# A change to a kernel

A Trainium2 kernel in Tile. Each change is traced through the code before it is run; then its result is given, and at the end why.

## The inputs

From the reference program:

~~~python
D_MODEL = 1024
BATCH = 1
SEQ = 512
DEPTH = 2
GRID_W = 64
CTX_LEN = 256
N_MIXERS = 3
DN_ALPHA = (2 * DEPTH) ** 0.25
DN_BETA = (8 * DEPTH) ** -0.25
LN_EPS = 1e-5
RK_HEAD = 64
RK_HEADS = D_MODEL // RK_HEAD
RK_DECAY_LORA = 64
RK_ICLR_LORA = 64
RK_GATE_LORA = 128
RK_DECAY_SCALE = math.exp(-0.5)
RK_GN_EPS = 64e-5
POOL_WINDOWS = (2, 4, 8, 16)
POOL_GROUP = D_MODEL // len(POOL_WINDOWS)
GDN_HEAD = 128
GDN_HEADS = D_MODEL // GDN_HEAD
GDN_CONV = 4
GDN_CHUNK = 64
GDN_NORM_EPS = 1e-6
GDN_IN = 4 * D_MODEL + 4 * GDN_HEADS
D_FF = 2816
N_EXPERTS = 8
TOP_K = 2
D_FF_EXPERT = 1408
N_RWKV_LAYERS = len(range(0, DEPTH, N_MIXERS))
N_POOL_LAYERS = len(range(1, DEPTH, N_MIXERS))
N_GDN_LAYERS = len(range(2, DEPTH, N_MIXERS))
N_DENSE_LAYERS = len(range(0, DEPTH, 2))
N_MOE_LAYERS = len(range(1, DEPTH, 2))
DEPTH_2 = 1
GLA_HEADS = 4
GLA_VAL_WIDTH = D_MODEL // 2
GLA_DV = GLA_VAL_WIDTH // GLA_HEADS
GLA_DK = GLA_DV // 2
GLA_KEY_WIDTH = GLA_HEADS * GLA_DK
def setup_inputs(seed=0):
    out = dict(first_inputs(seed))
    for name, value in second_inputs(seed + 1).items():
        if name != "x":
            out[name + "_2"] = value
    return out
def setup_inputs(seed=0):
    import zlib
    import numpy as np
    out = dict(_drawn_inputs(seed))
    spreads = {}
    factors = {'ctx': 2.813,
     'c_ctx': 2.87,
     'rk_lnx_b': 4.004,
     'moe_router_b': 3.148,
     'gla_norm_w_2': 9.849,
     'router_group_b_2': 12.626,
     'router_expert_b_2': 13.763,
     'final_norm_w_2': 8.029,
     'rk_k_k': 3.644,
     'norm2_w_2': 3.794}
    for name, (base, spread) in spreads.items():
        noise = np.random.default_rng([zlib.crc32(name.encode()), seed]).standard_normal(out[name].shape)
        drawn = base * np.exp(spread * noise) if base else spread * noise
        out[name] = jnp.asarray(drawn.astype(out[name].dtype))
    for name, factor in factors.items():
        out[name] = (out[name] * factor).astype(out[name].dtype)
    return out
~~~

## The kernel

This version passes the check below. Parts that the changes do not touch are left out, as marked.

~~~python
import itertools
import math
from contextlib import ExitStack
import numpy as np
import concourse.bass as bass
import concourse.tile as tile
from concourse import mybir
F32 = mybir.dt.float32
F32R = mybir.dt.float32r
I32 = mybir.dt.int32
AF = mybir.ActivationFunctionType
OP = mybir.AluOpType
# ... lines 13 to 15 left out
D = 1024
KB = 8
T = 512
NT = 4
TC = 256
TA = T + TC
DN_ALPHA = 4.0 ** 0.25
# ... lines 23 to 25 left out
class K:
# ... lines 27 to 44 left out
    def weights(self, ctx, bufs=3, side=None):
        self.wp = ctx.enter_context(self.tc.tile_pool(reuse_waits="tile", name="wraw", bufs=bufs, side=side))
    def wload(self, src, shape, queue=None):
        w = self.wp.tile(shape, F32, name="wraw")
        (queue or self.nc.sync).dma_start(out=w, in_=src)
        return w
    def split(self, raw, shape, pool=None, name="w", bufs=None, step=None, eng=None, later=False):
        return self.split_into([pool.tile(shape, F32R, name=name + n, bufs=bufs) for n in ("hi", "lo")], raw, step, eng,
                               later)
    def split_into(self, parts, raw, step=None, eng=None, later=False):
        nc = self.nc
        hi, lo = parts
        n = raw.shape[1]
        step = step or n
        for i in range(0, n, step):
            c = slice(i, i + step)
            t = nc.scalar.activation(hi[:, c], raw[:, c], AF.Copy)
            if later:
                self.tc.keep_in_program_order(t)
            (eng or nc.vector).tensor_tensor(out=lo[:, c], in0=raw[:, c], in1=hi[:, c].bitcast(F32), op=OP.subtract)
        return hi, lo
    def mm3(self, ps, l, r, start, stop, later=False):
        nc = self.nc
        t = nc.tensor.matmul(ps, lhsT=l[0], rhs=r[0], start=start, stop=False)
        if later:
            self.tc.keep_in_program_order(t)
        nc.tensor.matmul(ps, lhsT=l[0], rhs=r[1], start=False, stop=False)
        nc.tensor.matmul(ps, lhsT=l[1], rhs=r[0], start=False, stop=stop)
    def rstd(self, var, n, eps):
# ... lines 74 to 76 left out
        nc.scalar.activation(s, var, AF.Sqrt, scale=1.0 / n, bias=self.eps[eps])
# ... lines 78 to 81 left out
        t = self.sm.tile(shape, F32, name="rs_t")
        if shape[1:] == [1]:
            nc.vector.tensor_scalar(out=t, in0=r, scalar1=r, scalar2=v, op0=OP.mult, op1=OP.mult)
        else:
            nc.vector.tensor_tensor(out=t, in0=r, in1=r, op=OP.mult)
            nc.vector.tensor_tensor(out=t, in0=t, in1=v, op=OP.mult)
# ... lines 88 to 95 stand in the diff
FB = DFF // 128
class Affine:
    def __init__(self, k, cols, g, b):
        self.k, self.cols, self.src = k, cols, (g, b)
    def fold(self, pool, sc, sh=None):
        nc = self.k.nc
        g, b = self.cols
        sc2 = pool.tile([128, KB], F32, name="fsc")
        nc.vector.tensor_tensor(out=sc2, in0=g, in1=sc, op=OP.mult)
        if sh is None:
            return sc2
        sh2 = pool.tile([128, KB], F32, name="fsh")
# ... lines 108 to 116 stand in the diff
                if later:
                    k.tc.keep_in_program_order(t)
    def apply(self, x, out=None, eng=None, later=False):
        out, eng = x if out is None else out, eng or self.k.nc.vector
        t = eng.tensor_tensor(out=out, in0=x, in1=self.rows[0], op=OP.mult)
        if later:
            self.k.tc.keep_in_program_order(t)
        eng.tensor_tensor(out=out, in0=out, in1=self.rows[1], op=OP.add)
    def after(self, room, x, s):
        m, r = moments(self.k, room, x, s)
# ... lines 127 to 134 left out
def moments(k, room, x, s):
# ... lines 136 to 140 left out
    nc.scalar.activation(room(), x, AF.Square, bias=m, accum_out=v)
    return m, k.rstd(v, D, LN_EPS)
def normalise(k, room, x, s):
    m, r = moments(k, room, x, s)
    k.nc.vector.tensor_scalar(out=x, in0=x, scalar1=m, scalar2=r, op0=OP.add, op1=OP.mult)
def rms_out(k, x, w, out):
    nc = k.nc
    for xi, t in zip(x, out):
# ... lines 149 to 152 left out
def to_cm(k, pp, pool, x, scale, bias):
    nc = k.nc
    hi, lo = (pool.tile([128, KB, T], F32R, name="h" + n) for n in ("hi", "lo"))
    for tb in (2, 3, 1, 0):
        tok = slice(tb * 128, tb * 128 + 128)
        for kb in range(0, KB, 4):
# ... lines 159 to 162 left out
            for j in range(4):
                nc.scalar.activation(t[:, j], ps[:, j], AF.Identity, scale=scale[:, kb + j:kb + j + 1],
                                     bias=bias[:, kb + j:kb + j + 1])
            nc.vector.tensor_copy(out=hi[:, kb:kb + 4, tok], in_=t)
            nc.vector.tensor_tensor(out=lo[:, kb:kb + 4, tok], in0=t, in1=hi[:, kb:kb + 4, tok].bitcast(F32),
                                    op=OP.subtract)
    return hi, lo
def ffn(k, z, left, x, aff, sc, sh, gt, w1, w3, w2, aside, then):
    nc, tc = k.nc, k.tc
    with ExitStack() as ctx:
        hpool = ctx.enter_context(tc.tile_pool(reuse_waits="tile", name="ffn_h", bufs=1, side="right"))
        sc, sh = aff.fold(hpool, sc, sh)
        with tc.tile_pool(reuse_waits="tile", name="ffn_tp", bufs=2, space=PSUM) as pp:
            h = to_cm(k, pp, hpool, z, sc, sh)
        for tb in (2, 3, 1, 0):
            nc.scalar.activation(x[tb], z[tb], AF.Copy)
        left.close()
        wp = ctx.enter_context(tc.tile_pool(reuse_waits="tile", name="ffn_w", bufs=2))
# ... lines 181 to 184 left out
        steps = (None for a in aside for _ in a(lambda: pool.tile([128, D], F32, name="row", bufs=2),
                                                lambda: pa.tile([128, 512], F32, name="aside")))
        hid = {}
        def up(fb):
            ps = []
            for w in (w1, w3):
                src = w[:, fb * 128:(fb + 1) * 128].rearrange("(kb p) f -> p kb f", p=128)
                raw = k.wload(src, [128, KB, 128])
                s = k.split(raw, [128, KB, 128], pool=wp)
# ... lines 194 to 196 left out
                ps.append(p)
# ... lines 198 to 200 left out
            hi = pool.tile([128, T], F32R, name="hid", bufs=15)
            lo = pool.tile([128, T], F32R, name="hil", bufs=15)
# ... lines 203 to 205 left out
        def down(g, half, tbs, meanwhile):
            ps = {tb: po.tile([128, 512], F32, name="down") for tb in tbs}
            for f0 in range(0, GF, 2):
                n = min(2, GF - f0)
                src = w2[(g * GF + f0) * 128:(g * GF + f0 + n) * 128, half * 512:half * 512 + 512].rearrange(
# ... lines 211 to 215 left out
                for f, tb in order:
                    tok = slice(tb * 128, tb * 128 + 128)
                    hi, lo = hid[g * GF + f0 + f]
# ... lines 219 to 222 left out
        GF = FB // NG
# ... lines 224 to 238 left out
        for _ in steps:
            pass
        steps = iter(())
        then.begin(pool, lambda: [pool.tile([128, T], F32R, name=n, bufs=15) for n in ("hid", "hil")],
# ... lines 243 to 255 left out
        for _ in steps:
# ... lines 257 to 280 left out
def top2(k, pool, keep, l):
# ... lines 282 to 304 left out
    ex = pool.tile([128, NT], F32, name="t2_ex")
# ... lines 306 to 312 left out
class Lists:
    def __init__(self, k, pool, keep, masks, E, tag, hot_tile, blocks=4, rows=128):
# ... lines 315 to 323 left out
        self.dst, self.src = (keep.tile([128, 4, E], I32, name=n) for n in ("d_dst", "d_src"))
        self.sf = [keep.tile([128, NT], F32, name=f"d_sf{i}") for i in range(2)]
        with tc.tile_pool(reuse_waits="tile", name=tag + "dps", bufs=1, space=PSUM) as pp:
# ... lines 327 to 340 left out
        self.slot = pool.tile([128, n * 128], F32, name="slot")
        self.k.nc.gpsimd.iota(self.slot, pattern=[[1, n * 128]], base=0, channel_multiplier=0,
                              allow_small_or_imprecise_dtypes=True)
    def make(self, pool, pp, hot_tile, b0, b1, rows=128):
        k, nc, E, n = self.k, self.k.nc, self.E, b1 - b0
        w = (n - 1) * 128 + rows
        pd = [pp.tile([128, n, E], F32, name=f"d_pd{i}") for i in range(2)]
        for i in range(2):
            hot = hot_tile([128, NT, w])
            for tb in range(NT):
                nc.vector.tensor_scalar(out=hot[:, tb], in0=self.slot[:, b0 * 128:b0 * 128 + w],
# ... lines 352 to 358 left out
        nc.scalar.activation(f, pd[0][:rows], AF.Copy, bias=2.0 * T)
        nc.vector.tensor_tensor(out=f, in0=f, in1=pd[1][:rows], op=OP.add)
        nc.vector.tensor_scalar(out=t, in0=f, scalar1=float(T), scalar2=-float(T), op0=OP.is_ge, op1=OP.mult)
        nc.vector.tensor_tensor(out=self.src[:rows, b0:b1], in0=f, in1=t, op=OP.add)
        nc.vector.tensor_copy(out=self.dst[:rows, b0:b1], in_=f)
    def others(self, b0):
        tc = self.k.tc
        with tc.tile_pool(reuse_waits="tile", name="d_o", bufs=2) as pool, \
                tc.tile_pool(reuse_waits="tile", name="d_op", bufs=1, space=PSUM) as pp:
            self.slots(pool, 4)
            self.make(pool, pp, lambda sh: pool.tile(sh, F32R, name="hot"), b0, 4)
# ... lines 370 to 374 left out
def gather_rows(k, out, rows, idx):
    return k.nc.gpsimd.indirect_dma_start(out=out, out_offset=None, in_=rows,
                                          in_offset=bass.IndirectOffsetOnAxis(ap=idx, axis=0))
# ... lines 378 to 380 left out
def experts(k, ctx, tag, E, NF, xrows, yrows, dst, src, cnt, w1, w3, w2, variants, most, least=0, sums=None):
    nc, tc = k.nc, k.tc
    NFB = NF // 128
    S = 64
    n = -(-NFB // 3)
    widths = [128 * (NFB // n + (i < NFB % n)) for i in range(n)]
    WD = max(widths)
    FH = -(-NFB // 2)
    ahead = sums is not None
    spare = sums and list(sums.x)
    pg = ctx.enter_context(tc.tile_pool(reuse_waits="tile", name=tag + "g", bufs=2, space=PSUM))
    wp = ctx.enter_context(tc.tile_pool(reuse_waits="tile", name=tag + "w", bufs=3))
    hp = ctx.enter_context(tc.tile_pool(reuse_waits="tile", name=tag + "h", bufs=2))
    two = hp.tile([128, S], F32, name="two", bufs=1)
    nc.vector.tensor_tensor(out=two, in0=k.ident[:, 0:S], in1=k.ident[:, S:2 * S], op=OP.add)
    turn = [0, 0]
    def load(src, shape):
        i = turn[0]
        turn[0] += 1
        if i % 5 < 2:
            raw = hp.tile(shape, F32, name=f"raw{turn[1]}", bufs=2)
            nc.sync.dma_start(out=raw, in_=src)
            return raw
        return k.wload(src, shape)
    def parts(src, shape):
        i = turn[0]
        raw = load(src, shape)
        name, bufs = (f"w{turn[1]}", 1) if i % 4 == 0 else ("w", None)
        out = [wp.tile(shape, F32R, name=name + q, bufs=bufs) for q in ("hi", "lo")]
        return k.split_into(out, raw, 1 if i == 0 else None)
    def room(i):
        return hp.tile([128, KB, 256], F32, name=f"xf{i}", bufs=1)
    def places(i):
        r = spare[0:2] if spare else two_rows()
        return r, room(i), spare[2:4] if spare else r, sums and hp.tile([128, 2], F32, name=f"share{i}", bufs=1)
    def two_rows():
        r = room(1).rearrange("p (a b) t -> p a (b t)", a=2)
        return [r[:, i] for i in range(2)]
    def fetch(e, b0, rx):
# ... lines 420 to 426 stand in the diff
            tok = slice(i * 128, i * 128 + 128)
            for q in range(2):
                ps = pg.tile([128, 4, 128], F32, name="tp")
                for j in range(4):
                    kb = q * 4 + j
                    t = nc.tensor.transpose(ps[:, j], r[:, kb * 128:(kb + 1) * 128], k.ident)
                    if later and j == 0:
                        tc.keep_in_program_order(t)
                if sums is None:
                    nc.scalar.activation(rx[1][:, q * 4:q * 4 + 4, tok], ps, AF.Copy)
                else:
                    for j in range(4):
                        kb = q * 4 + j
                        nc.scalar.activation(rx[1][:, kb, tok], ps[:, j], AF.Identity, scale=sums.cols[0][:, kb:kb + 1],
                                             bias=sums.cols[1][:, kb:kb + 1])
# ... lines 442 to 454 left out
    def row_out(out, ps, c, share, on_act):
        if sums:
            r = ps.shape[0]
            nc.vector.scalar_tensor_tensor(out=out, in0=ps, scalar=share[0:r], in1=sums.gt[0:r, c], op0=OP.mult,
                                           op1=OP.mult)
        elif on_act:
            nc.scalar.activation(out, ps, AF.Copy)
        else:
            nc.vector.tensor_copy(out=out, in_=ps)
    class Rows:
        def __init__(self, e, b0, tiles):
            self.e, self.b0, self.tiles = e, b0, tiles
        def __call__(self, i, c):
            return self.tiles[i][:, c]
        def done(self, q, c, sizes):
            if q == 3:
                for i, r in enumerate(sizes):
                    at = (slice(0, r), self.b0 + i, slice(self.e, self.e + 1))
                    if sums:
                        scatter_rows(k, yrows, self.tiles[i][0:r], sums.at[at], compute_op=OP.add)
                    else:
                        scatter_rows(k, yrows, self.tiles[i][0:r], dst[at])
    class LastRows:
        def __init__(self):
            self.now, self.left = {}, None
        def __call__(self, i, c):
            name, bufs = ("silu", 3) if i else (f"gu{c.start // 256 % 2}", 1)
            self.now[i] = hp.tile([128, WD], F32, name=name, bufs=bufs)[:, :256]
            return self.now[i]
        def done(self, q, c, sizes):
            ys = [self.now[i][0:r] for i, r in enumerate(sizes)]
            if self.left:
                self.left()
            self.left = lambda: sums.take(q, c, ys, lambda: pg.tile([128, 2, 256], F32, name="up", bufs=4))
            if q == 3:
                self.left()
    def results(e, b0, rx):
        return LastRows() if sums and e == E - 1 and b0 == 0 else Rows(e, b0, rx[2])
    def whole_weights(e, b0, N, rx, nxt):
        xf = rx[1]
        hid = hp.tile([128, NFB, N], F32, name="hs")
        c0 = 0
        for ci, n in enumerate(widths):
            f0, nf = c0 // 128, n // 128
            ps = []
            for w in (w1, w3):
                ws = w_in(w, e, c0, n, load)
# ... lines 502 to 506 left out
                ps.append(p)
# ... lines 508 to 547 left out
    def body(e, b0, units, rx, nxt):
# ... lines 549 to 554 left out
        for i, half in pieces:
# ... lines 556 to 559 left out
            hs.append(hp.tile([128, NFB, S] if units == 1 else [128, NFB, 2, n], F32 if units == 1 else F32R, name="hs"))
        c0 = 0
        for ci, n in enumerate(widths):
            acts = []
            for i, w in enumerate((w1, w3)):
                ws = w_in(w, e, c0, n, parts)
                for (b, half), x, h in zip(pieces, xs, hs):
# ... lines 567 to 570 left out
                    if half:
# ... lines 572 to 577 left out
                        pt = [pg.tile([128, nf, S], F32, name="tp") for _ in range(2)]
                        for q, t in enumerate((acts.pop(0), g)):
# ... lines 580 to 584 left out
                        else:
                            a = hp.tile([128, WD // 128, S], F32, name="silu", bufs=3)[:, :nf]
# ... lines 587 to 590 left out
                    else:
                        if i == 0:
                            s = hp.tile([128, WD], F32, name="silu", bufs=3)[:, :n]
                            nc.scalar.activation(s, ps, AF.Silu)
                            acts.append(s)
                            continue
                        s = acts.pop(0)
# ... lines 598 to 601 left out
                    nc.scalar.activation(h[:, f0:f0 + nf, 0], a, AF.Copy)
                    nc.vector.tensor_tensor(out=h[:, f0:f0 + nf, 1], in0=a, in1=h[:, f0:f0 + nf, 0].bitcast(F32),
                                            op=OP.subtract)
# ... lines 605 to 607 left out
        ys = results(e, b0, rx)
        if units == 1:
            narrow_out(e, hs[0], ys, sums and rx[3][:, 0:1])
            return
        for q in range(4):
            c = slice(q * 256, q * 256 + 256)
            ws = w_out(e, c, parts)
            for (b, half), h in zip(pieces, hs):
                y = ys(b, c)
                share = sums and rx[3][:, b:b + 1]
# ... lines 618 to 620 left out
                if half:
                    t = hp.tile([S, 256], F32, name="yl", bufs=1)
                    nc.scalar.activation(t, ps[S:2 * S], AF.Copy)
                    nc.vector.tensor_tensor(out=t, in0=ps[0:S], in1=t, op=OP.add)
                    row_out(y[0:S], t, c, share, True)
                else:
                    row_out(y, ps, c, share, q < 3)
# ... lines 628 to 631 left out
    def choose(e, rv, b0, vs, rx, rn):
        if len(vs) == 1:
            if rn:
                fetch(e + 1, 0, rn)
            elif ahead and not b0:
                if vs[0] == 4:
                    rest(e, rv, lambda: now(e, 2))
                sums.begin(room(0))
            body(e, b0, vs[0], rx, lambda: prep(rn, True) if rn else None)
            if rn and vs[0] == 4:
                fetch(e, 2, rx)
                prep(rx)
                rest(e, rv, lambda: rx)
            return
        m = (len(vs) - 1) // 2
        with tc.If(rv < b0 * 128 + int(vs[m] * S) + 1) as c:
            choose(e, rv, b0, vs[:m + 1], rx, rn)
        with c.Else():
            choose(e, rv, b0, vs[m + 1:], rx, rn)
    def now(e, b0):
        rx = places(0)
        fetch(e, b0, rx)
        prep(rx)
        return rx
    def rest(e, rv, rx):
# ... lines 657 to 663 stand in the diff
            rx = rn
        return
    for b0 in (0, 2):
        with tc.If(most > 128 * b0):
            for e in range(E):
                rv = count(e)
                with tc.If(rv > (128 * b0 or least)):
                    choose(e, rv, b0, variants, now(e, b0), None)
class Experts64:
    PARTS, RAWS = 3, 3
    def __init__(self, k, ctx, tag, E, w1, w3, w2):
        self.k, self.E, self.w2 = k, E, w2
        tc = k.tc
        self.todo = [w[e].rearrange("(p kb) f -> p (kb f)", p=128)[:, j * 2048:(j + 1) * 2048]
                     for e in range(E) for w in (w1, w3) for j in range(2)]
        self.rp = ctx.enter_context(tc.tile_pool(reuse_waits="tile", name=tag + "r", bufs=1))
        self.wp = ctx.enter_context(tc.tile_pool(reuse_waits="tile", name=tag + "w", bufs=self.PARTS))
        self.hp = ctx.enter_context(tc.tile_pool(reuse_waits="tile", name=tag + "h", bufs=2))
        self.raw, self.parts, self.w2raw, self.n = [], [], {}, 0
        for _ in range(3 + self.RAWS):
            self.load()
        self.load2(0)
    def place(self):
        self.n += 1
        if self.n % (3 + self.RAWS) < 3:
            return self.k.wp.tile([128, 2048], F32, name="wraw")
        return self.rp.tile([128, 2048], F32, name="raw", bufs=self.RAWS)
    def load(self):
        if self.todo:
            raw = self.place()
            self.k.nc.sync.dma_start(out=raw, in_=self.todo.pop(0))
            self.raw.append(raw.rearrange("p (a b) -> p a b", a=4))
    def load2(self, e):
        self.w2raw[e] = []
        for h in range(2):
            raw = self.place() if e == self.E - 1 else self.hp.tile([128, 2 * D], F32, name="w2raw", bufs=3)
            self.k.nc.sync.dma_start(out=raw, in_=self.w2[e].rearrange("(p fb) n -> p (fb n)", p=128)[
                :, h * 2 * D:(h + 1) * 2 * D])
            self.w2raw[e].append(raw.rearrange("p (a n) -> p a n", a=2))
# ... lines 703 to 708 stand in the diff
        return self.parts.pop(0)
    def run(self, ctx, tag, x, p, xrows, yrows, share, dst, src):
        k, hp, E = self.k, self.hp, self.E
        nc, tc = k.nc, k.tc
        NF, S = 512, 64
        NFB = NF // 128
        pg = ctx.enter_context(tc.tile_pool(reuse_waits="tile", name=tag + "g", bufs=1, space=PSUM))
        two = hp.tile([128, S], F32, name="two", bufs=1)
        nc.vector.tensor_tensor(out=two, in0=k.ident[:, 0:S], in1=k.ident[:, S:2 * S], op=OP.add)
        dst2, src2 = (hp.tile([128, E // 2], I32, name=n, bufs=1) for n in ("dst2", "src2"))
        for j in range(2):
            nc.vector.tensor_copy(out=src2[j * S:j * S + S], in_=src[0:S, 0, j:E:2])
        for j in range(2):
            nc.vector.tensor_copy(out=dst2[j * S:j * S + S], in_=dst[0:S, 0, j:E:2])
        R, X, GU, HID, Y = {}, {}, {}, {}, {}
        def fetch(q):
            R[q] = hp.tile([128, D], F32, name="xr")
            gather_rows(k, R[q], xrows, src2[:, q:q + 1])
        def prep(q):
            r = R.pop(q).rearrange("t (p kb) -> t kb p", kb=KB)
            ps = pg.tile([128, KB, 2, S], F32, name="tp")
            for kb in range(KB):
                nc.tensor.transpose(ps[:, kb].rearrange("p a s -> p (a s)"), r[:, kb], k.ident)
            x = hp.tile([128, KB, 2, 2, S], F32R, name="xx")
            for j in range(2):
                nc.scalar.activation(x[:, :, j, 0], ps[:, :, j], AF.Copy)
                nc.vector.tensor_tensor(out=x[:, :, j, 1], in0=ps[:, :, j], in1=x[:, :, j, 0].bitcast(F32),
                                        op=OP.subtract)
            X[q] = x
        def up(e, i):
# ... lines 739 to 748 left out
            g = hp.tile([128, NF], F32, name=f"gu{i}", bufs=1)
            if i == 0:
                nc.scalar.activation(g, ps, AF.Copy)
# ... lines 752 to 754 left out
        def turn(e):
            ps = pg.tile([128, 2, NFB, S], F32, name="tu")
            for i in range(2):
                g = GU.pop((e, i)).rearrange("t (p f) -> t f p", f=NFB)
                for f in range(NFB):
                    nc.tensor.matmul(ps[:, i, f], lhsT=g[:, f], rhs=two, start=True, stop=True)
            h = hp.tile([128, NFB, S], F32, name="hid")
# ... lines 762 to 764 left out
        def down(e):
            h, raws = HID.pop(e), self.w2raw.pop(e)
            j = e % 2
            if j == 0:
                Y[e // 2] = hp.tile([128, D], F32, name="ye")
# ... lines 770 to 775 left out
            nc.scalar.activation(y[:, 0:512], ps[0:S], AF.Copy)
            nc.vector.tensor_copy(out=y[:, 512:], in_=ps[S:2 * S])
            if j and e < E - 1:
                scatter_rows(k, yrows, Y.pop(e // 2), dst2[:, e // 2:e // 2 + 1])
# ... lines 780 to 794 left out
        for e in range(E):
# ... lines 796 to 808 left out
            if e == E - 2:
                assert not self.todo
                self.load2(E - 1)
            if e % 2 and e + 1 < E:
                prep(e // 2 + 1)
# ... lines 814 to 817 left out
        tc.keep_in_program_order(nc.scalar.activation(root, k.part, AF.Sqrt))
        for tb in range(NT):
            others(tb, rows[tb])
        down(E - 1)
        y = Y.pop(q)
        names = itertools.cycle(("yo", "up0", "yo", "up1"))
        for tb in range(NT):
# ... lines 825 to 830 left out
def rows_of(k, pool, yrows, tb):
    out = []
    for i in range(2):
        r = pool.tile([128, D], F32, name="yrow", bufs=8)
        k.nc.sync.dma_start(out=r, in_=yrows[i * T + tb * 128:i * T + tb * 128 + 128])
        out.append(r)
    return out
def token_rows(k, dram, tag):
    rows = dram.tile([T + 1, D], F32, name=tag + "xrows")
    k.nc.scalar.dma_start(out=rows[T:].rearrange("o (p c) -> (o p) c", p=128), in_=k.zero)
    return rows
def logits(k, rp, pp, x, rw, rb, E, rs):
    nc = k.nc
    lg = rp.tile([128, NT, E], F32, name="lg")
    for tb in range(NT):
        r = rs(tb)
        pl = pp.tile([128, E], F32, name="pl")
        for kb in range(0, KB, 4):
# ... lines 849 to 852 left out
            nc.scalar.activation(t, ps, AF.Copy)
            for j in range(4):
                nc.tensor.matmul(pl, lhsT=t[:, j], rhs=rw[:, kb + j], start=kb + j == 0, stop=kb + j == KB - 1)
        nc.vector.scalar_tensor_tensor(out=lg[:, tb], in0=pl, scalar=r, in1=rb, op0=OP.mult, op1=OP.add)
    return lg
# ... lines 858 to 867 left out
class Moe1:
    E = 8
    def __init__(self, k, ctx, x, aff, ln, sc, sh, gt, router_w, router_b, w1, w3, w2):
        self.k, self.ctx, self.x, self.aff, self.ln, self.sc, self.sh, self.gt = k, ctx, x, aff, ln, sc, sh, gt
        self.rw, self.rb, self.w = router_w, router_b, (w1, w3, w2)
        self.keep = ctx.enter_context(k.tc.tile_pool(reuse_waits="tile", name="moe1", bufs=1, side="right"))
        self.dram = ctx.enter_context(k.tc.tile_pool(reuse_waits="tile", name="moe1d", bufs=1, space=DRAM))
        self.xrows = token_rows(k, self.dram, "m1")
    def prepare(self, pool, wparts, parts, tp, yp):
# ... lines 877 to 879 left out
        self.xres = dram.tile([T + 128, D], F32, name="xres")
        nc.scalar.dma_start(out=self.xres[T:], in_=self.xrows[T:].to_broadcast([128, D]))
        self.share = share_table(k, dram)
        keep = self.keep
        self.cols = self.aff.fold(keep, self.sc(), self.sh())
        rw = pool.tile([128, KB, E], F32, name="rw")
# ... lines 886 to 892 stand in the diff
        nc = k.nc
        tbs = (two, two + 1)
        for tb in tbs:
            nc.sync.dma_start(out=self.xrows[tb * 128:(tb + 1) * 128], in_=x[tb])
        pl = [self.yp()[:, :E] for _ in tbs]
        for kb in range(0, KB, 2):
            ps = self.tp()
            for j in range(2):
                for i, tb in enumerate(tbs):
                    nc.tensor.transpose(ps[:, j * 256 + i * 128:j * 256 + i * 128 + 128],
                                        x[tb][:, (kb + j) * 128:(kb + j + 1) * 128], k.ident)
            t = self.pool.tile([128, 512], F32, name="row", bufs=2)
            nc.scalar.activation(t, ps, AF.Copy)
            for j in range(2):
                for i in range(2):
                    nc.tensor.matmul(pl[i], lhsT=t[:, j * 256 + i * 128:j * 256 + i * 128 + 128], rhs=self.rwt[:, kb + j],
                                     start=kb + j == 0, stop=kb + j == KB - 1)
# ... lines 910 to 918 stand in the diff
        nc, tc = k.nc, k.tc
        with tc.tile_pool(reuse_waits="tile", name="m1_r", bufs=1) as rp:
            masks, self.p = top2(k, rp, keep, self.lg)
            ls = Lists(k, rp, keep, masks, E, "m1", lambda sh: rp.tile(sh, F32R, name="hot", bufs=2))
            dst, src, cnt = ls.dst, ls.src, ls.cnt
        self.ln.load(ctx.enter_context(tc.tile_pool(reuse_waits="tile", name="moe1l", bufs=1)))
        share_out(k, self.share, self.p)
        self.tok = keep.tile([128, 2], F32, name="l_tok")
        nc.vector.tensor_copy(out=self.tok, in_=src[:, 0:2, E - 1])
        self.sums = self.lg[:, :, 0:4]
        self.at = keep.tile([128, 4, E], I32, name="l_at")
        t = keep.tile([128, 4, E], F32, name="l_t")
        nc.vector.tensor_scalar(out=t, in0=src, scalar1=T, scalar2=k.part, op0=OP.is_ge, op1=OP.mult)
        nc.vector.tensor_tensor(out=self.at, in0=src, in1=t, op=OP.add)
        with ExitStack() as ectx:
# ... lines 934 to 939 stand in the diff
        self.ln.after(room, self.x[tb], s)
    def begin(self, room):
        k, x = self.k, self.x
        nc = k.nc
        room = room.rearrange("p (i a) b -> p i (a b)", i=4)
        self.hot = room[:, 0:2]
        nc.gpsimd.iota(room[:, 2], pattern=[[1, T]], base=0, channel_multiplier=0, allow_small_or_imprecise_dtypes=True)
        for i in range(2):
            nc.gpsimd.tensor_scalar(out=self.hot[:, i], in0=room[:, 2], scalar1=self.tok[:, i:i + 1], scalar2=None,
                                    op0=OP.is_equal)
        for tb in range(NT):
            nc.gpsimd.dma_start(out=x[tb], in_=self.xres[tb * 128:(tb + 1) * 128])
    def take(self, q, c, ys, psum):
        nc = self.k.nc
        for two in range(0, NT, 2):
# ... lines 955 to 961 left out
            for j in range(2):
                xc = self.x[two + j][:, c]
                nc.vector.scalar_tensor_tensor(out=xc, in0=ps[:, j], scalar=1.0, in1=xc, op0=OP.mult, op1=OP.add,
                                               accum_out=self.sums[:, two + j, q:q + 1])
def share_table(k, dram):
    share = dram.tile([2 * T + 1, 1], F32, name="share")
    k.nc.scalar.dma_start(out=share[2 * T:], in_=k.zero[0:1, 0:1])
    return share
def share_out(k, share, p):
    for i in range(2):
        k.nc.scalar.dma_start(out=share[i * T:i * T + T].rearrange("(tb p) o -> p (tb o)", p=128), in_=p[i])
def zero_rows(k, dram, name, rest=0, later=False):
# ... lines 974 to 976 left out
    if later:
        k.tc.keep_in_program_order(t)
    rows = dram.tile([2 * T + 1 + rest, D], F32, name=name)
# ... lines 980 to 982 left out
def moe2(k, x, yrows, norm_w, nwc, group_w, group_b, expert_w, expert_b, w1, w3, w2, final_w, out):
# ... lines 984 to 986 left out
    with ExitStack() as ctx:
        pool = ctx.enter_context(tc.tile_pool(reuse_waits="tile", name="moe2", bufs=1))
        dram = ctx.enter_context(tc.tile_pool(reuse_waits="tile", name="moe2d", bufs=1, space=DRAM))
        xrows = token_rows(k, dram, "m2")
        share = share_table(k, dram)
# ... lines 992 to 999 left out
        ex = Experts64(k, ectx, "m2b", E, w1, w3, w2)
        with tc.tile_pool(reuse_waits="tile", name="m2_r", bufs=1) as rp:
# ... lines 1002 to 1004 left out
            for a, b, src in ((0, G, group_b), (G, W, expert_b)):
                nc.scalar.dma_start(out=rb[:, a:b], in_=bass.AP(tensor=src.tensor, offset=src.offset,
                                                               ap=[[0, 128], [1, b - a]]))
            def norm(tb):
                t = ex.hp.tile([128, D], F32, name="ye" if tb < 2 else "xr")
# ... lines 1010 to 1013 left out
                ss = k.sm.tile([128, 1], F32, name="rms_ss")
                nc.vector.tensor_tensor(out=ss, in0=two[:, 0:1], in1=two[:, 1:2], op=OP.add)
                r = k.rstd(ss, D, RMS_EPS)
                nc.vector.scalar_tensor_tensor(out=t, in0=x[tb], scalar=r, in1=nw, op0=OP.mult, op1=OP.mult)
                nc.scalar.dma_start(out=xrows[tb * 128:(tb + 1) * 128], in_=t)
                return r
# ... lines 1020 to 1027 stand in the diff
            mine = gl[:, :, :, None].to_broadcast([128, NT, G, G])
            theirs = gl[:, :, None, :].to_broadcast([128, NT, G, G])
            nc.vector.tensor_tensor(out=gt, in0=theirs, in1=mine, op=OP.is_gt)
            nc.vector.tensor_tensor(out=eq, in0=theirs, in1=mine, op=OP.is_equal)
            nc.vector.tensor_tensor(out=eq, in0=eq, in1=k.lower[:, None, :G, :G].to_broadcast([128, NT, G, G]),
                                    op=OP.mult)
# ... lines 1034 to 1041 left out
            nc.vector.tensor_tensor(out=ge, in0=gl, in1=gm[:, :, None].to_broadcast([128, NT, G]), op=OP.subtract)
# ... lines 1043 to 1047 left out
            el = lg[:, :, G:].rearrange("p t (g e) -> p t g e", g=G)
# ... lines 1049 to 1054 left out
            for i in range(2):
                m = rp.tile([128, NT, G, PG], F32, name=f"e_m{i}")
                nc.vector.tensor_tensor(out=m, in0=m8[i][:, :, None].to_broadcast([128, NT, G, PG]), in1=gsb,
                                        op=OP.mult)
                masks.append(m.rearrange("p t g e -> p t (g e)"))
                nc.vector.tensor_tensor(out=p[i], in0=p[i], in1=gw, op=OP.mult)
# ... lines 1061 to 1066 stand in the diff
        pool = ctx.enter_context(tc.tile_pool(reuse_waits="tile", name="m2_o", bufs=1))
        def done(tb):
            t = pool.tile([128, D], F32, name="out", bufs=NT)
            rms_out(k, [x[tb]], fw, [t])
            nc.sync.dma_start(out=out[tb * 128:(tb + 1) * 128], in_=t)
        for tb in range(NT):
            done(tb)
        with tc.If(most > 64):
            more = zero_rows(k, dram, "m2more", 64)
            ls.others(0)
            nc.gpsimd.iota(dst[0:64, 0], pattern=[[0, E]], base=2 * T + 1, channel_multiplier=1)
            with ExitStack() as ectx:
                experts(k, ectx, "m2", E, 512, xrows, more, dst, src, cnt, w1, w3, w2, (4,), most, least=64)
# ... lines 1080 to 1105 left out
def in_weights(k, wp, w_in, nw):
    halves = lambda *cs: [(q * 4, 4, c0, 512) for c0 in cs for q in range(2)]
    todo = halves(512) + [(0, KB, c0, n) for c0, n in ((0, 256), (256, 256), (1440, 128))]
    todo += halves(1024, 1568, 2080, 2592)
    for kb, nb, c0, n in todo:
        raw = k.wload(w_in[kb * 128:(kb + nb) * 128, c0:c0 + n].rearrange("(kb p) f -> p kb f", p=128), [128, nb, n])
        k.nc.gpsimd.tensor_tensor(out=raw, in0=raw, in1=nw[:, kb:kb + nb, None].to_broadcast([128, nb, n]), op=OP.mult)
        yield k.split(raw, [128, nb, n], pool=wp)
def mixer2(k, x, finish, nw, w_in, wf, bf, wb, bb, gla_norm_w, w_out, rope, attn_bias, triF, triB, aside):
    nc, tc = k.nc, k.tc
    with ExitStack() as ctx:
# ... lines 1117 to 1132 left out
        def decays(turned, room):
            la, e = mixed[:, :, :512], mixed[:, :, 512:]
            for tb in range(NT):
# ... lines 1136 to 1138 left out
                nc.scalar.activation(e[:, tb], e[:, tb], AF.Exp, scale=-1.0)
                nc.scalar.activation(e[:, tb], e[:, tb], AF.Ln, bias=1.0)
                nc.vector.scalar_tensor_tensor(out=la[:, tb], in0=ps, scalar=0.0, in1=e[:, tb], op0=OP.min,
                                               op1=OP.subtract)
            for z, tri in ((0, triF), (1, triB)):
                for p in range(2):
# ... lines 1145 to 1150 left out
                    ex, ei = two[:, :T], two[:, T:]
# ... lines 1152 to 1165 left out
        with tc.tile_pool(reuse_waits="tile", name="mx_u", bufs=1) as up, tc.tile_pool(reuse_waits="tile", name="mx_p", bufs=2, space=PSUM) as pp, \
                tc.tile_pool(reuse_waits="tile", name="mx_w", bufs=2) as wp:
            weights = in_weights(k, wp, w_in, nw)
            hi = up.tile([128, KB, T], F32R, name="uhi")
            lo = up.tile([128, KB, T], F32R, name="ulo")
# ... lines 1171 to 1180 left out
            room = lambda: pp.tile([128, D], F32, name="room", bufs=1)
# ... lines 1182 to 1230 left out
        def linear():
            gp = gctx.enter_context(tc.tile_pool(reuse_waits="tile", name="gla", bufs=1))
            pp = gctx.enter_context(tc.tile_pool(reuse_waits="tile", name="gla_p", bufs=1, space=PSUM))
            st = {}
            for z in range(2):
                for p in range(2):
                    S = gp.tile([128, 8, 128], F32, name=f"st{z}{p}")
# ... lines 1238 to 1296 left out
        def dilated():
            ap_ = actx.enter_context(tc.tile_pool(reuse_waits="tile", name="att", bufs=1, side="right"))
            pp = actx.enter_context(tc.tile_pool(reuse_waits="tile", name="att_p", bufs=2, space=PSUM, side="right"))
# ... lines 1300 to 1321 left out
            for tb in range(NT):
                sums = ap_.tile([128, 8], F32, name="sums", bufs=2)
# ... lines 1324 to 1351 left out
        with tc.tile_pool(reuse_waits="tile", name="mo", bufs=1) as op_, tc.tile_pool(reuse_waits="tile", name="mo_p", bufs=2, space=PSUM) as pp, \
                tc.tile_pool(reuse_waits="tile", name="mo_w", bufs=2) as wp:
            hi, lo = [], []
# ... lines 1355 to 1376 left out
C = 64
# ... lines 1378 to 1382 left out
    same = cp.tile([128, 128], F32, name="same")
# ... lines 1384 to 1386 left out
    k.same = same
# ... lines 1388 to 1404 left out
        rows = v.shape[0] * KB
# ... lines 1406 to 1413 left out
def rwkv(k, ctx, x_dram, ctx_dram, first, turns, P, triF, triB, gt_row, aside=()):
    nc, tc = k.nc, k.tc
    pool = ctx.enter_context(tc.tile_pool(reuse_waits="tile", name="rw", bufs=1))
    dram = ctx.enter_context(tc.tile_pool(reuse_waits="tile", name="rwd", bufs=1, space=DRAM))
# ... lines 1418 to 1427 left out
def rw_project(k, x_dram, ctx_dram, first, turns, P, col, hg, F, aside, scan):
    nc, tc = k.nc, k.tc
    KK, KA, A0 = 6, 7, 9
    with ExitStack() as ctx, ExitStack() as most:
        k.weights(ctx, bufs=3, side="right")
        last = ctx.enter_context(tc.tile_pool(reuse_waits="tile", name="rp_l", bufs=1, side="right"))
        wp = ctx.enter_context(tc.tile_pool(reuse_waits="tile", name="rp_w", bufs=2, side="right"))
        pr = ctx.enter_context(tc.tile_pool(reuse_waits="tile", name="rp_r", bufs=4, space=PSUM, side="right"))
        pool = most.enter_context(tc.tile_pool(reuse_waits="tile", name="rp", bufs=1))
        pp = most.enter_context(tc.tile_pool(reuse_waits="tile", name="rp_p", bufs=4, space=PSUM))
# ... lines 1438 to 1458 left out
        aff = first(places + places[:2], places[2], lambda: pr.tile([128, 512], F32, name="pr"),
# ... lines 1460 to 1516 left out
        def parts(m, t0):
            out = []
            for kb in range(KB):
                xm = mixed(m, kb, t0)
                hi = last.tile([128, TA], F32R, name="xhi", bufs=8)
                lo = last.tile([128, TA], F32R, name="xlo", bufs=8)
# ... lines 1523 to 1640 left out
        for _ in steps:
            pass
class Scan:
# ... lines 1644 to 1646 left out
    def begin(self):
        next(self.steps)
# ... lines 1649 to 1652 left out
def rw_scan(k, ctx, units, P, col, hg, F, tris, Out):
# ... lines 1654 to 1656 left out
    GS = 4
    GT = GS * C
    if True:
        pool = ctx.enter_context(tc.tile_pool(reuse_waits="tile", name="rs", bufs=1))
        dram = ctx.enter_context(tc.tile_pool(reuse_waits="tile", name="rsd", bufs=2, space=DRAM))
        pp = ctx.enter_context(tc.tile_pool(reuse_waits="tile", name="rs_p", bufs=1, space=PSUM))
        ring0, right = (ctx.enter_context(ExitStack()) for _ in range(2))
        rings = [ring0.enter_context(tc.tile_pool(reuse_waits="tile", name="rs_0", bufs=4))]
# ... lines 1665 to 1679 left out
        def four(g, z, grp, p):
# ... lines 1681 to 1692 left out
            b0, kd, kk, rt = bk[:, :, 0], bk[:, :, 1], kr[:, :, 0], kr[:, :, 1]
            AR = g["ring"].tile([128, 2, GS, 2, C], F32, name="AR")
            BK = pool.tile([128, 2, GS, 2, C], F32, name="BK", bufs=1)
# ... lines 1696 to 1757 left out
        def invert(g):
# ... lines 1759 to 1765 left out
            for eng, cs, tmp in ((nc.vector, range(n), pool.tile([128, 182], F32, name="ta", bufs=1)),
                                 (nc.gpsimd, range(n, 32), pool.tile([128, 256], F32, name="tb", bufs=1))):
# ... lines 1768 to 1810 left out
        def chain(g, two, end):
# ... lines 1812 to 1823 left out
            for n, i in enumerate(order):
# ... lines 1825 to 1829 left out
                for p in range(two, two + 2):
# ... lines 1831 to 1833 left out
                    for b in range(2):
                        S = state[z][:, 2 * p + b]
# ... lines 1836 to 1889 left out
        def before(two, tb):
            cs = slice(two * 256, two * 256 + 512)
            tok = slice(tb * 128, tb * 128 + 128)
            lg = pool.tile([128, 2, GS, 2, C], F32, name="BK", bufs=1).rearrange("p a b c d -> p a (b c d)")
# ... lines 1894 to 1948 left out
        rings.append(right.enter_context(tc.tile_pool(reuse_waits="tile", name="rs_1", bufs=4, side="right")))
# ... lines 1950 to 1975 left out
        drain(out.second(1))
        yield out
class Out:
    def __init__(self, k, x_dram, w_o, gt_row, pool, ps, room):
        self.k, self.x, self.w, self.pool, self.ps, self.room = k, x_dram, w_o, pool, ps, room
# ... lines 1981 to 1983 left out
        self.sums = pool.tile([128, NT, 4], F32, name="sums")
    def fetch(self, tbs, kbs, mixed):
        nc = self.k.nc
        for tb in tbs:
            nc.sync.dma_start(out=self.z[tb][:, :kbs * 128], in_=mixed[tb, :, :kbs * 128])
        for tb in tbs:
            for kb in range(0, kbs, 4):
                self.turn(tb, kb, self.z[tb][:, kb * 128:kb * 128 + 512])
            nc.scalar.dma_start(out=self.z[tb], in_=self.x[tb * 128:(tb + 1) * 128])
    def turn(self, tb, kb, rows):
# ... lines 1994 to 1997 left out
        hi, lo = (t[:, kb:kb + 4, tb % 2 * 128:tb % 2 * 128 + 128] for t in self.m)
        nc.scalar.activation(hi, ps, AF.Copy)
        nc.vector.tensor_tensor(out=lo, in0=ps, in1=hi.bitcast(F32), op=OP.subtract)
    def weights(self, q, c, eng=None):
        k = self.k
        raw = self.pool.tile([128, 4, 256], F32, name="raw", bufs=2)
        k.nc.sync.dma_start(out=raw, in_=self.w[q * 512:(q + 1) * 512, c].rearrange("(kb p) f -> p kb f", p=128))
        return k.split(raw, [128, 4, 256], pool=self.pool, bufs=2, eng=eng)
# ... lines 2006 to 2015 left out
    def first(self, mixed):
        nc = self.k.nc
        tbs = (2, 3)
# ... lines 2019 to 2030 left out
        for tb in tbs:
            self.norm(tb)
            yield
    def second(self, q, mixed=None):
        if mixed is not None:
            self.fetch((1, 0), KB // 2, mixed)
            yield
        for i in range(4):
            c = slice(i * 256, i * 256 + 256)
            w = self.weights(q, c)
            for tb in (1, 0):
                ps = self.ps()[:, :256]
                self.product(ps, tb, q, w, True, True)
                gated(self.k, self.pool, self.z[tb][:, c], ps, self.gt[:, c], 1.0 if q else DN_ALPHA,
                      self.sums[:, tb, i:i + 1])
                yield
        if q:
            for tb in (1, 0):
                self.norm(tb)
def pool_consts():
    out = np.zeros((4, 128, 128), np.float32)
    for g, w in enumerate((2, 4, 8, 16)):
        for t in range(64):
            lo, hi = max(t - w // 2, 0), min(t + w // 2, 64)
# ... lines 2055 to 2058 left out
class Ada:
    def __init__(self, k, ctx, c, c_ctx, ada_w, ada_b):
        self.k, self.w, self.b = k, ada_w, ada_b
        nc, tc = k.nc, k.tc
        self.keep = ctx.enter_context(tc.tile_pool(reuse_waits="tile", name="ada", bufs=1))
        dram = ctx.enter_context(tc.tile_pool(reuse_waits="tile", name="adad", bufs=1, space=DRAM))
# ... lines 2065 to 2069 left out
        with tc.tile_pool(reuse_waits="tile", name="ada0", bufs=1) as p, tc.tile_pool(reuse_waits="tile", name="ada0p", bufs=1, space=PSUM) as pp:
# ... lines 2071 to 2087 left out
        for kb, raw in enumerate(places):
# ... lines 2089 to 2145 left out
def norms(k, ctx, brief, g, b, more):
    keep = ctx.enter_context(k.tc.tile_pool(reuse_waits="tile", name="norms", bufs=1))
# ... lines 2148 to 2152 left out
class PoolMixer:
    def __init__(self, k, xt, aff, sc, gt_row, pool_w, pool_scale, pool_mix):
        self.k, self.xt, self.aff, self.sc, self.gt_row = k, xt, aff, sc, gt_row
        self.w, self.scale, self.mix = pool_w, pool_scale, pool_mix
    def begin(self, pool, wparts, room, tp, yp):
        k = self.k
        nc = k.nc
        self.pool, self.room, self.tp, self.yp = pool, room, tp, yp
        gt = self.gt_row(pool)
        t = k.rows(pool, self.scale, name="row", bufs=2)
        nc.vector.tensor_tensor(out=gt, in0=gt, in1=t, op=OP.mult)
        self.aff.load(pool, DN_ALPHA)
        sc = self.aff.fold(pool, self.sc())
        self.mt = pool.tile([128, 4, 128], F32, name="mix")
        nc.sync.dma_start(out=self.mt, in_=self.mix.rearrange("g s t -> s g t"))
        self.ws = []
        for gi in range(4):
            raw = k.wload(self.w[gi].rearrange("(kb p) n -> p kb n", p=128), [128, 2, 256])
            for j in range(2):
                nc.vector.scalar_tensor_tensor(out=raw[:, j], in0=raw[:, j], scalar=sc[:, 2 * gi + j:2 * gi + j + 1],
                                               in1=gt[:, gi * 256:gi * 256 + 256], op0=OP.mult, op1=OP.mult)
            self.ws.append([w.rearrange("p (a b) -> p a b", a=2) for w in k.split_into(wparts(), raw.rearrange(
                "p a b -> p (a b)"))])
    def steps(self, two):
        k, xt = self.k, self.xt
        nc = k.nc
        hi, lo = (self.room[0][:, :, i * 256:i * 256 + 256] for i in range(2))
        res = self.room[1].bitcast(F32).rearrange("p (a b) t -> p a (b t)", a=4)
        tbs = (two, two + 1)
        for i, tb in enumerate(tbs):
# ... lines 2183 to 2192 left out
        for i, tb in enumerate(tbs):
# ... lines 2194 to 2207 left out
class Then:
    def __init__(self, first, second):
        self.first, self.second = first, second
    def begin(self, *a):
        self.first.begin(*a)
        self.second.prepare(*a)
# ... lines 2214 to 2218 left out
def whole(tc, A, out):
    with ExitStack() as ctx:
# ... lines 2221 to 2231 left out
        dram = ctx.enter_context(tc.tile_pool(reuse_waits="tile", name="top_d", bufs=1, space=DRAM))
# ... lines 2233 to 2274 left out
~~~

## The check

Each version is built for the chip and then run in the instruction-level simulator with its race detector on. The run must end, and the outputs must be finite and agree with the reference within bounds. A version can fail by a data race, a semaphore race, a deadlock, NaN or inf, wrong values, a read of memory that it has not written, or a refusal by the build. The simulator fills memory that was never written with NaN and refuses most reads of bytes that still belong to an earlier tile. Tile gives a tile its slot at its first write; tiles of one tag take their slots in the order in which the code first writes them, while other ready work may be reordered; a deadlock over slots is found when the kernel is built.

## Change 1, to the kernel above

~~~diff
--- before.py
+++ after.py
@@ -88,8 +88,8 @@
         nc.vector.tensor_scalar(out=t, in0=t, scalar1=-0.5, scalar2=1.5, op0=OP.mult, op1=OP.add)
         nc.vector.tensor_tensor(out=r, in0=r, in1=t, op=OP.mult)
         return r
-    def rows(self, pool, src, n=D, name="rows", bufs=None):
-        t = pool.tile([128, n], F32, name=name, bufs=bufs)
+    def rows(self, pool, src, n=D, name="rows", bufs=None, out=None):
+        t = pool.tile([128, n], F32, name=name, bufs=bufs) if out is None else out
         self.nc.scalar.dma_start(out=t, in_=bass.AP(tensor=src.tensor, offset=src.offset, ap=[[0, 128], [1, n]]))
         return t
 DFF = 2816
@@ -108,9 +108,9 @@
         nc.vector.tensor_tensor(out=sh2, in0=b, in1=sc, op=OP.mult)
         nc.vector.tensor_tensor(out=sh2, in0=sh2, in1=sh, op=OP.add)
         return sc2, sh2
-    def load(self, pool, scale=1.0, tag="", later=False):
+    def load(self, pool, scale=1.0, later=False, rooms=None):
         k = self.k
-        self.rows = [k.rows(pool, v, name=n + tag) for v, n in zip(self.src, ("lg", "lb"))]
+        self.rows = [k.rows(pool, v, name=n, out=r) for v, n, r in zip(self.src, ("lg", "lb"), rooms or (None, None))]
         if scale != 1.0:
             for r in self.rows:
                 t = k.nc.vector.tensor_scalar(out=r, in0=r, scalar1=scale, scalar2=None, op0=OP.mult)
@@ -420,7 +420,7 @@
         for i, r in enumerate(rx[0]):
             gather_rows(k, r, xrows, src[:, b0 + i, e:e + 1])
             if sums:
-                gather_rows(k, rx[3][:, i:i + 1], sums.share, dst[:, b0 + i, e:e + 1])
+                tc.keep_in_program_order(gather_rows(k, rx[3][:, i:i + 1], sums.share, dst[:, b0 + i, e:e + 1]))
         nc.gpsimd.memset(rx[1][:, 0, 0:1], 0.0)
     def prep(rx, later=False):
         for i, r in enumerate(rx[0]):
@@ -657,7 +657,13 @@
         with tc.If(rv > 256):
             choose(e, rv, 2, variants, rx(), None)
     if ahead:
-        rx = now(0, 0)
+        r = two_rows()
+        rx = r, room(0), spare[2:4], hp.tile([128, 2], F32, name="share0", bufs=1)
+        fetch(0, 0, rx)
+        w = k.wp.tile([128, 2, D], F32, name="wraw")
+        sums.affine([w[:, i] for i in range(2)])
+        prep(rx)
+        rx = spare[0:2], *rx[1:]
         for e in range(E):
             rn = places((e + 1) % 2) if e + 1 < E else None
             choose(e, count(e), 0, variants, rx, rn)
@@ -703,6 +709,20 @@
     def split(self, **a):
         self.parts.append(self.k.split(self.raw.pop(0), [128, 4, 512], pool=self.wp, **a))
         self.load()
+    def begin(self):
+        k, todo = self.k, []
+        for _ in range(self.PARTS):
+            raw = self.raw.pop(0)
+            hi, lo = (self.wp.tile([128, 4, 512], F32R, name="w" + n) for n in ("hi", "lo"))
+            k.tc.keep_in_program_order(k.nc.scalar.activation(hi, raw, AF.Copy))
+            self.parts.append((hi, lo))
+            todo.append((hi, lo, raw))
+        def rest():
+            for hi, lo, raw in todo:
+                k.tc.keep_in_program_order(k.nc.vector.tensor_tensor(out=lo, in0=raw, in1=hi.bitcast(F32),
+                                                                     op=OP.subtract))
+                self.load()
+        return rest
     def next(self):
         if not self.parts:
             self.split(**({} if self.todo or len(self.raw) > 2 else {"step": 1}))
@@ -886,7 +906,6 @@
         nc.sync.dma_start(out=rw, in_=self.rw.rearrange("(kb p) e -> p kb e", p=128))
         self.rbt, self.rwt = fold_router(k, pool, tp(), k.rows(pool, self.rb, n=E, name="rb"), rw, *self.cols)
         self.lg = keep.tile([128, NT, E], F32, name="lg")
-        self.aff.load(pool, DN_ALPHA, "2")
         self.pool, self.tp, self.yp = pool, tp, yp
     def steps(self, two):
         k, x, E = self.k, self.x, self.E
@@ -910,9 +929,6 @@
             yield
         for tb, q in zip(tbs, pl):
             nc.vector.tensor_tensor(out=self.lg[:, tb], in0=q, in1=self.rbt, op=OP.add)
-        for tb in tbs:
-            self.aff.apply(x[tb], eng=nc.gpsimd)
-            nc.sync.dma_start(out=self.xres[tb * 128:(tb + 1) * 128], in_=x[tb])
         yield
     def run(self):
         k, x, E, ctx, keep = self.k, self.x, self.E, self.ctx, self.keep
@@ -934,6 +950,11 @@
             self.gt = self.gt(ectx.enter_context(tc.tile_pool(reuse_waits="tile", name="moe1k", bufs=1)))
             experts(k, ectx, "m1", E, 1408, self.xrows, self.xres, dst, src, cnt, *self.w, (1, 2, 2.25, 2.5, 3, 4),
                     largest(k, keep, cnt), sums=self)
+    def affine(self, rooms):
+        self.aff.load(None, DN_ALPHA, later=True, rooms=rooms)
+        for tb in range(NT):
+            self.aff.apply(self.x[tb], later=True)
+            self.k.nc.sync.dma_start(out=self.xres[tb * 128:(tb + 1) * 128], in_=self.x[tb])
     def finish(self, room, tb):
         s = self.k.sm.tile([128, 1], F32, name="ln_s1")
         self.k.nc.vector.tensor_reduce(out=s, in_=self.sums[:, tb], axis=AX.X, op=OP.add)
@@ -1020,8 +1041,7 @@
             with tc.tile_pool(reuse_waits="tile", name="m2_sq", bufs=2, space=PSUM, side="right") as sp, \
                     tc.tile_pool(reuse_waits="tile", name="m2_tp", bufs=2, space=PSUM) as pp:
                 lg = logits(k, rp, pp, x, rw, rb, W, norm)
-            for _ in range(ex.PARTS):
-                ex.split(step=1, eng=nc.gpsimd, later=True)
+            second = ex.begin()
             gl = lg[:, :, :G]
             gt = rp.tile([128, NT, G, G], F32, name="g_gt")
             eq = rp.tile([128, NT, G, G], F32, name="g_eq")
@@ -1061,6 +1081,7 @@
             ls = Lists(k, rp, pool, masks, E, "m2", lambda sh: ex.hp.tile(sh, F32R, name="xx"), 1, 64)
             dst, src, cnt = ls.dst, ls.src, ls.cnt
         share_out(k, share, p)
+        second()
         most = largest(k, pool, cnt)
         with ectx:
             ex.run(ectx, "m2b", x, p, xrows, yrows, share, dst, src)
~~~

### Trace

1. Hunks in order:
- `K.rows` takes `out=`.
- `Affine.load` loses `tag` and gains `rooms`.
- `fetch` keeps the share gather in program order.
- The `ahead` start in `experts` gathers into tile `xf1`. It takes one `wraw` tile [128, 2, 1024] for the affine rows, runs `sums.affine`, then `prep`, then rebinds `rx`.
- `Experts64.begin` writes three `whi` tiles at once and returns `rest`, which writes three `wlo` tiles and calls `load`.
- `Moe1.prepare` drops the load of `lg2`/`lb2`.
- `Moe1.steps` drops the apply and the `xres` store. `Moe1.affine` now does both.
- `moe2` calls `ex.begin()`, and calls `second()` after `share_out`.

2. Signature check. Printed callers, beside the new one in `Moe1.affine`, are `self.aff.load(pool, DN_ALPHA)` and `self.ln.load(...)`. Both fit the new parameters, and `prepare`, which passed "2", is gone. With `rooms` absent the zip uses `(None, None)` and tiles are made as before. With `rooms` a list of two APs, `pool` is None and unused because `out` is given. Callers in omitted lines cannot be judged.

3. Who writes the affine rows before they are read? `w[:, 0]` and `w[:, 1]` are each [128, 1024]. The scalar queue DMA broadcasts g and b into them, `tensor_scalar` multiplies each by 4^0.25 in place, then `apply` reads both. All is ordinary tile traffic with generated waits. `w` takes 2048 floats, 8 KiB. `in_weights` and `Experts64.place` also request 2048 floats under `wraw`. If they draw from the same pool, the slot does not grow.

4. Can the `wraw` slot for `w` block? There are three slots. The first write of `w` comes before any expert weight load, since those are issued from `body` inside an If. The last three holders before it are raw tiles whose splits precede it in code. `w` is released after the apply for tb=3, which needs only `x` and `w`. No later tile is needed, so there is no cycle.

5. Is `x` still intact when `affine` reads it? Formerly `places(0)` gave `spare[0:2]`, that is `x[0]` and `x[1]`, as gather destinations. That would now destroy unsaved values. The new code uses `r = two_rows()`, the halves of `xf1` [128, 8, 256] viewed as [128, 2, 1024]. `fetch(0, 0, rx)` writes those halves, `share0`, and one column of `xf0`. None is `x`. `rx[2] = spare[2:4]` is only written by results in `body`, later. Between `steps` and `run` the printed lines write no `x`. Lines 257 to 280 and 2214 to 2218 are omitted and not guessed at.

6. Affine for tb=0, 1, 2, 3: `out=x` is scaled and then shifted on VectorE, and sync stores it to `xres[tb*128:...]`. The Trainium skill's DMA page says a shared queue does not order dependent DMAs and a completion wait is needed. Here the store reads a tile and writes a tracked DRAM tile, so generated dependencies supply the wait. Next users: `fetch(1, 0, rn)` gathers into `x[0]`, `x[1]`, a WAR against the store. Results into `x[2]`, `x[3]` are the same. `scatter_rows(k, yrows, ...)` adds into `xres`, a WAW on the DRAM tile. All follow the four stores in code. Rows 512 to 639 are still zeroed in `prepare`.

7. Is stale `r` used after its tile is replaced? `prep(rx)` transposes both halves of `xf1` into `xf0`. Then `rx = spare[0:2], *rx[1:]`, so a later `fetch(e, 2, rx)` at e=0 for variant 4 writes `x[0]`, `x[1]`, as before, and not the old `xf1`. At e=0 `places(1)` makes a new `xf1` with one buffer. Its first write is the `memset` in `fetch(1, 0, rn)`, after the transposes, so its slot frees. `share0` keeps its name, shape [128, 2] and bufs=1. At e=1 `places(0)` renews `xf0` as in the old loop. At e=7 `rn` is None, and `now(7, 2)` and `sums.begin(room(0))` are unchanged. Closed by the rebinding line.

8. Were both columns of `share0` written? The loop over `rx[0]` has i=0 and 1, so yes. `gather_rows` returns the instruction, so the order call has its argument.

9. `affine` against `begin` of Moe1: `begin` reloads `x[tb]` from `xres` by a gpsimd DMA, after the scatters and stores in code. That RAW on the DRAM tile gives the wait. The value is alpha times the affine plus the scattered sums, the same as before.

10. Removed apply in `steps`: the logits read un-affined `x` before it, and `xrows` is stored from un-affined `x`. Neither changes. The later apply follows those reads as a tracked WAR. GpSimd did this before and VectorE does it now, all fp32 in SBUF, which is legal.

11. `Experts64` slots. Initial loads n=1..6: n%6 < 3 gives n=1, 2, 6 in `wraw`, and n=3, 4, 5 in `raw`, three each. `begin` pops raws 1, 2, 3, and makes `whi` three times and `wlo` three times with bufs=3. Nothing exceeds a slot. `rest` subtracts raw 1 and loads n=7 (`wraw`, freed slot of 1), then n=8 (slot of 2), then n=9 (`raw`, slot of 3). For its slot, each load waits for the `lo` written just before it.

12. Could something between `begin` and `second` need a full slot? The printed routing lines use `rp`, and `Lists` takes `xx` from `ex.hp`. `share_out` uses the scalar queue. None takes `wraw`, `raw`, `whi` or `wlo`. The omitted routing lines are not guessed at.

13. Is `lo` read before being written? The readers are in `ex.run`, called after `second()`, and `next` pops `parts` in order 1, 2, 3. The tuple form matches `split`. Shapes: raw rearranged is [128, 4, 512], equal to hi and lo. Loads still total one per part, so `assert not self.todo` at e=E-2 sees the same count. Operands are F32R outputs from ACT and VectorE, as in `split_into`.

14. Does holding the subtracts in program order close a cycle on VectorE? They need raws loaded long before and `hi` from ACT, whose activations come earlier. Neither waits on later VectorE work.

15. Space: `lg2`/`lb2` leave a pool, saving 8 KiB, and `hp` names are unchanged. No PSUM tile is added.

16. Weighing: no fault follows from a printed line. The riskiest new access is the gather of expert 1's rows into `x[0]`, `x[1]` after the late store to `xres`, along with the temporary use of `xf1`. The tracked WAR on `x` closes the first and `rx = spare[0:2], *rx[1:]` the second. The remaining doubt lies in omitted lines that might touch `x` or call `load` with a tag. The forecast is a pass.

Verdict before the run: it passes the check (chance of passing: 82 in 100).

### Result

The version passed the check.

## Why change 1 passed

A near version deadlocked:

~~~text
DeadlockException: Deadlock detected!
Tile xf1_13515 (needed by I-13525, BassTileConditionalBlock from kernel.py::647) is waiting for a slot of tag 'xf1' (without tag= or offset=, a tile's tag is its name) of pool 'm1h' (bufs=1); all of that tag's slots are held by xf1_13446.
If the tiles on a line above must be live at the same time, raise bufs= for their tag or give some of them another tag.
  line 2291, in kernel: with _tile.TileContext(nc, schedule_with_timeline_sim=True) as tc:
~~~

From that version to this one:

~~~diff
--- before.py
+++ after.py
@@ -664,4 +664,5 @@
         sums.affine([w[:, i] for i in range(2)])
         prep(rx)
+        rx = spare[0:2], *rx[1:]
         for e in range(E):
             rn = places((e + 1) % 2) if e + 1 < E else None
~~~

The easiest break is the new temporary gather room. `r = two_rows()` calls `room(1)`, the tile `xf1` with `bufs=1`, because `x[0]` and `x[1]` still hold values that `sums.affine` must store.

`prep(rx)` transposes those halves into `xf0`. At e=0 `places(1)` then makes another `xf1`. Inside the conditional, `fetch(e + 1, 0, rn)` writes it first through `nc.gpsimd.memset(rx[1][:, 0, 0:1], 0.0)`. The width 4 variant later runs `fetch(e, 2, rx)`. With `rx = spare[0:2], *rx[1:]` that gather goes into `x[0]` and `x[1]`, which `affine` has stored by then. The last use of the first `xf1` is therefore `prep(rx)`, before the loop, and the one slot comes free.

The near version lacks only that rebinding. There `rx[0]` still names the first `xf1`, and `fetch(e, 2, rx)` and its `prep` use it inside the same conditional, after the new `xf1` is written. The message shows this: `xf1_13515`, needed by the `BassTileConditionalBlock` I-13525, waits while `xf1_13446` holds the only slot. The deciding rule is in the message: a tag with `bufs=1` holds one live tile. The block that needs the new tile also contains the old tile's last use, so the old tile cannot be released first. The build stops and nothing reaches a chip.

The trace in hindsight. The forecast was right. Step 7 decided it: it asked whether "stale `r`" is used after its tile is replaced, followed `fetch(e, 2, rx)` for variant 4, and closed on the rebinding line. The near version's deadlock confirms that line carries the case, though step 7 did not spell out that its absence would give a cycle. Recounted: the first six loads put n=1, 2, 6 in `wraw` and n=3, 4, 5 in `raw`; the next three go to `wraw`, `wraw`, `raw`. `lg2` and `lb2` took 8 KiB. Steps 2, 5 and 12 left omitted lines open; the pass settles for the checker that those lines break nothing.

To carry over. When a gather room is temporarily moved into a tile of a tag with one buffer, follow the tuple that carries it into every later branch, and check that no branch still uses the old tile after the tag's next tile is first written.
